# A change to a kernel

A Trainium2 kernel in Tile. Each change is traced through the code before it is run; then its result is given, and at the end why.

## The inputs

From the reference program:

~~~python
D_MODEL = 1024
BATCH = 1
SEQ = 2048
DEPTH = 1
GLA_HEADS = 4
GLA_DK = 64
GLA_DV = 128
GLA_QK_WIDTH = GLA_HEADS * GLA_DK
GLA_WIDTH = GLA_HEADS * GLA_DV
GATE_RANK = 16
GATE_NORMALIZER = 16.0
CHUNK = 64
CONV_WIDTH = D_MODEL // 2
CONV_GROUPS = 8
CONV_K = 3
MIX_WIDTH = GLA_WIDTH + CONV_WIDTH
D_FF = int(math.ceil(8 * D_MODEL / 3 / 256) * 256)
NORM_EPS = 1e-6
COL_Q = GLA_QK_WIDTH
COL_K = GLA_QK_WIDTH
COL_V = GLA_WIDTH
COL_G = GLA_WIDTH
COL_A = GATE_RANK
COL_CB = CONV_WIDTH
COL_CC = CONV_WIDTH
COL_CH = CONV_WIDTH
IN_COLS = COL_Q + COL_K + COL_V + COL_G + COL_A + COL_CB + COL_CC + COL_CH
kernel_name = "hymba_gla_shortconv_block"
_drawn_inputs = setup_inputs
def setup_inputs(seed: int = 0) -> dict:
    key = jax.random.key(seed)
    ks = jax.random.split(key, 16)
    f32 = jnp.float32
    n = lambda k, shape, scale: (jax.random.normal(k, shape, f32) * scale)
    return {
        "x": n(ks[0], (BATCH, SEQ, D_MODEL), 1.0),
        "norm1_g": 1.0 + n(ks[1], (DEPTH, D_MODEL), 0.02),
        "w_in": n(ks[2], (DEPTH, D_MODEL, IN_COLS), D_MODEL ** -0.5),
        "w_gate_up": n(ks[3], (DEPTH, GATE_RANK, GLA_QK_WIDTH), GATE_RANK ** -0.5),
        "b_gate": n(ks[4], (DEPTH, GLA_QK_WIDTH), 0.01),
        "gla_norm_g": 1.0 + n(ks[5], (DEPTH, GLA_DV), 0.02),
        "conv_w": n(ks[6], (DEPTH, CONV_K, CONV_WIDTH), CONV_K ** -0.5),
        "w_out": n(ks[7], (DEPTH, MIX_WIDTH, D_MODEL), MIX_WIDTH ** -0.5),
        "norm2_g": 1.0 + n(ks[8], (DEPTH, D_MODEL), 0.02),
        "w_ffn_gate": n(ks[9], (DEPTH, D_MODEL, D_FF), D_MODEL ** -0.5),
        "w_ffn_up": n(ks[10], (DEPTH, D_MODEL, D_FF), D_MODEL ** -0.5),
        "w_ffn_down": n(ks[11], (DEPTH, D_FF, D_MODEL), D_FF ** -0.5),
        "norm_f_g": 1.0 + n(ks[12], (D_MODEL,), 0.02),
    }
def setup_inputs(seed=0):
    import zlib
    import numpy as np
    out = dict(_drawn_inputs(seed))
    spreads = {}
    factors = {'b_gate': 8.0, 'gla_norm_g': 6.834, 'norm2_g': 4.98, 'norm_f_g': 2.887}
    for name, (base, spread) in spreads.items():
        noise = np.random.default_rng([zlib.crc32(name.encode()), seed]).standard_normal(out[name].shape)
        drawn = base * np.exp(spread * noise) if base else spread * noise
        out[name] = __import__('jax').numpy.asarray(drawn.astype(out[name].dtype))
    for name, factor in factors.items():
        out[name] = (out[name] * factor).astype(out[name].dtype)
    return out
~~~

## The kernel

This version passes the check below. Parts that the changes do not touch are left out, as marked.

~~~python
from contextlib import ExitStack, contextmanager
from collections import deque
from functools import partial
from itertools import chain
import concourse.bass as bass
import concourse.tile as tile
from concourse import mybir
from concourse._compat import with_exitstack
from concourse.masks import make_identity
F32 = mybir.dt.float32
F32R = mybir.dt.float32r
U32 = mybir.dt.uint32
# ... lines 13 to 17 left out
P = 128
D = 1024
SEQ = 2048
PB = 512
NB = SEQ // PB
KD = D // P
PT = PB // P
HEADS = 4
# ... lines 26 to 28 left out
LAST_GROUP = GROUPS[-1]
# ... lines 30 to 37 left out
C_G1, C_G2, C_GF, C_BG, C_GN, C_CW = 0, 8, 16, 24, 26, 27
N_SMALL = 39
@with_exitstack
def tile_hymba_block(ctx, tc, x, xt, win, wa, wgu, wout, wffn, wdown, wdown_first, small, out):
    nc = tc.nc
    act, dve, pool, pe = nc.scalar, nc.vector, nc.gpsimd, nc.tensor
    def pool_of(name, bufs, **kw):
        return ctx.enter_context(tc.tile_pool(name=name, bufs=bufs, **kw))
# ... lines 46 to 54 left out
    mixer = mixing.enter_context(tc.tile_pool(name="mixer", bufs=1))
    mtiny = mixing.enter_context(tc.tile_pool(name="mtiny", bufs=2))
    bx = [mixing.enter_context(tc.tile_pool(name="bx", bufs=11)), None]
    ident = const.tile([P, P], F32, name="ident")
# ... lines 59 to 77 left out
    carry = mixer.tile([P, HEADS, P], F32, name="carry")
# ... lines 79 to 87 left out
    s_kq, s_d, s_v, s_g = scratch("sk", 4), scratch("sd", 2), scratch("sv", 4), scratch("sg", 4)
# ... lines 89 to 99 left out
        for half in range(2)
    ]
    s_h2 = {n: [dram.tile([P, PB], F32, name=f"sf{n}_{k}") for k in range(4)] for n in LATER}
    s_h2p = {
        n: [made_ahead(f"sh{n}_{k}", n) for k in range(4)] for _, n in PRODUCTS
    }
    s_h1 = {
        n: [made_ahead(f"si{n}_{k}", n) for k in range(4)] for _, n in PRODUCTS
    }
    def col(c):
        return sml[:, c : c + 1]
    def bank(name="mm"):
        return ps.tile([P, PB], F32, name=name, tag="mm")
    def tt(name):
        return tp.tile([P, PB], F32, name=name, tag="t")
    def bt(name, shape=(P, PB)):
        return bx[0].tile(list(shape), F32, name=name, tag="b")
    def load(dst, src):
        return nc.sync.dma_start(dst, src)
    def store(dst, src):
        return nc.sync.dma_start(dst, src)
    last_hi, last_lo, raw_loads = [], [], []
    last_out = []
    unit_splits, unsplit = [], []
    @contextmanager
    def behind(marks):
        with ExitStack() as stack:
            for m in marks:
                stack.enter_context(tc.issue_after(m.ins))
            yield
    tails, late, ordered = {}, [], []
    def queued(eng, issue):
        with behind([tails[eng]] if eng in tails else []):
            tails[eng] = issue()
        return tails[eng]
    def catch_up():
        while late:
            last_lo[:] = [queued(dve, late.pop(0))]
    def split_in_order(src, hi, lo, gain=None):
        scale = 1.0 if gain is None else gain
        last_hi[:] = [queued(act, lambda: act.activation(hi, src, AF.Copy, scale=scale))]
        catch_up()
        top = hi.bitcast(F32)
        if gain is None:
            late.append(lambda: dve.tensor_tensor(lo, src, top, ALU.subtract))
        else:
            late.append(
                lambda: dve.scalar_tensor_tensor(lo, src, gain, top, ALU.mult, ALU.subtract)
# ... lines 148 to 159 left out
    def newton(y, v, l, y0):
        dve.tensor_tensor(l, y0, y0, ALU.mult)
        dve.scalar_tensor_tensor(l, l, -0.5, v, ALU.mult, ALU.mult)
        dve.scalar_tensor_tensor(y, l, 1.5, y0, ALU.add, ALU.mult)
    def column_rstd(ssq, n, rb=None):
        rb = ssq if rb is None else rb
        tot = bank("tot")
# ... lines 167 to 169 left out
    def position_rstd(n, *sums, into=()):
        s, rb = bank("rs"), bank("rb_ps")
        tot, v, l = [s[:, i * PT : (i + 1) * PT] for i in range(3)]
        y = tiny.tile([P, PT], F32, name="py", tag="py")[:]
        for t in range(PT):
            for i, ssq in enumerate(sums):
# ... lines 176 to 179 left out
        dve.tensor_scalar(v, tot, 1.0 / n, EPS, ALU.mult, ALU.add)
        rsqrt_by_exponent(v, l, y)
        rep = bt("rep", (P, PT, P))
        last_rep[:] = [
            dve.tensor_copy(rep[:], y.rearrange("p (t c) -> p t c", c=1).to_broadcast([P, PT, P]))
        ]
        for dst in (rb, *into):
            for t in range(PT):
                pe.transpose(dst[:, t * P : (t + 1) * P], rep[:, t, :], ident[:])
        return rb
    def rsqrt_by_exponent(v, l, y):
        li = l.bitcast(I32)
        dve.tensor_scalar(li, v.bitcast(I32), 1, None, ALU.arith_shift_right)
        dve.tensor_scalar(y.bitcast(I32), li, -1, 0x5F3759DF, ALU.mult, ALU.add)
        for _ in range(3):
            dve.tensor_tensor(l, v, y, ALU.mult)
            dve.scalar_tensor_tensor(l, l, -0.5, y, ALU.mult, ALU.mult)
            dve.scalar_tensor_tensor(y, l, 1.5, y, ALU.add, ALU.mult)
    last_rep = []
    def finish_rstd(v, tot, n, rb=None):
        l, y0 = bt("l"), bt("y0")
        act.activation(l[:], tot[:], AF.Ln, bias=eps[:], scale=1.0 / n)
        act.activation(y0[:], l[:], AF.Exp, scale=-0.5)
        dve.tensor_scalar(v[:], tot[:], 1.0 / n, EPS, ALU.mult, ALU.add)
        newton((v if rb is None else rb)[:], v[:], l[:], y0[:])
    background = []
    pace, ahead, hurry = [0], [], []
    def step():
        while background:
            try:
                next(background[0])
                return
            except StopIteration:
                background.pop(0)
    def tick():
        pace[0] += 1
        if pace[0] % 2 == 0 or hurry:
# ... lines 217 to 235 stand in the diff
    def split_op(src):
        o = opp.tile([P, 2, PB], F32R, name="op", tag="op")
        split(src, o[:, 0, :], o[:, 1, :])
        return o
    def no_operands():
        return {b: [] for _, b in PRODUCTS}
    def combine(src, g, rb, put):
        order = [kj for k in range(4) for kj in ((k, 0), (k, 1), (k + 4, 1), (k + 4, 0))]
        ahead = deque()
        def fetch():
            if order:
                k, j = order.pop(0)
                h = bt("h")
                load(h[:], src(k, j))
                ahead.append((k, j, h))
        def quad():
            k, j, h = ahead.popleft()
            fetch()
            return scaled(col(g + k), rb[j], h)
        fetch()
        fetch()
        for k in range(4):
            b11 = quad()
            put("B11", k, b11)
            yield
            b12, t1 = quad(), bt("t1")
            pool.tensor_tensor(t1[:], b12[:], b11[:], ALU.subtract)
            put("T1", k, t1)
            yield
            b22 = quad()
            pool.tensor_tensor(t1[:], b22[:], t1[:], ALU.subtract)
            put("T2", k, t1)
            yield
            pool.tensor_tensor(b12[:], b22[:], b12[:], ALU.subtract)
            put("T3", k, b12)
            yield
            b21 = quad()
            put("B21", k, b21)
            yield
            pool.tensor_tensor(t1[:], b21[:], t1[:], ALU.subtract)
            put("T4", k, t1)
            yield
            put("B22", k, b22)
            yield
    halves = []
    def weight_quarter(src):
# ... lines 282 to 284 left out
        else:
            h = wqp.tile([P, 2, PB], F32R, name="wq", tag="wq")
            if n == PB // 2:
                halves.append(h[:, :, n:])
            h = h[:, :, 0:n]
        split(src, h[:, 0, :], h[:, 1, :])
        catch_up()
        return h
    def raw_weights(src):
        n = src.shape[-1]
        raw = rawp.tile([P, 4 * PB], F32, name="raw", tag="raw")[:, 0 : 4 * n]
        raw = raw.rearrange("p (a n) -> p a n", a=4)
        raw_loads.append(load(raw, src))
        return raw
    def unit_weights(src, raw=None, between=()):
        raw = raw_weights(src) if raw is None else raw
        between = iter(between)
        def others():
            for job in next(between, ()):
                job()
        n = src.shape[-1]
        a11, a12, a22, a21 = [raw[:, i, :] for i in range(4)]
        s1 = rawp.tile([P, PB], F32, name="s1", tag="s1", bufs=1)[:, 0:n]
        w = {"A11": weight_quarter(a11)}
        pool.tensor_tensor(s1, a21, a22, ALU.add)
# ... lines 310 to 312 left out
        others()
        w["S2"] = weight_quarter(a11)
        others()
        w["A12"] = weight_quarter(a12)
        others()
        w["S3"] = weight_quarter(a21)
        others()
        pool.tensor_tensor(a12, a12, a11, ALU.subtract)
        w["S4"] = weight_quarter(a12)
        others()
        w["A22"] = weight_quarter(a22)
        others()
# ... lines 325 to 334 left out
    def unit(src, ops, into=None, onto=None, raw=None, between=()):
        w = unit_weights(src, raw, between)
        if ordered:
            catch_up()
            ordered.clear()
        unit_splits[:] = last_hi + last_lo
        with behind(unit_splits):
            for y, o in unsplit:
                split(y[:], o[:, 0, :], o[:, 1, :])
        unsplit.clear()
        def mul(i, o=None):
            first = o is None
            o = bank() if first else o
            n, m = PRODUCTS[i]
            for k in range(len(ops[m])):
                product_step(o, w[n], ops[m], k, first)
            tick()
            return o
        def plus(t, o):
            dve.tensor_tensor(t[:], o[:], t[:], ALU.add)
            return t
        def copied(name, o, at):
            if onto is not None:
                return plus(onto[at], o)
            t = tt(name) if into is None else into[at]
            last_out[:] = [act.activation(t[:], o[:], AF.Copy)]
            return t
        oa = mul(0)
        c11 = copied("c11", oa, (0, 0))
        ob = mul(1)
        c22 = copied("c22", ob, (1, 1))
        mul(2, oa)
        c12 = copied("c12", oa, (0, 1))
        plus(c11, mul(3))
        mul(4, oa)
        plus(c22, oa)
        mul(5, ob)
        plus(c12, ob)
        mul(6, oa)
        if into is not None or onto is not None:
            copied("c21", oa, (1, 0))
        return [(0, 0, c11, False), (1, 1, c22, False), (0, 1, c12, False), (1, 0, oa, True)]
    def settled(c, in_psum):
        if not in_psum:
            return c
        s = tt("c11")
        act.activation(s[:], c[:], AF.Copy)
        return s
    last_silu = []
    def silu(c, in_psum):
# ... lines 385 to 419 stand in the diff
        h, raw_op, rows, w = {}, {}, {}, {}
        for j in range(2):
            for k in range(KD):
                if j:
                    h[k, j] = bt("h")
                elif k < 4:
                    h[k, j] = tiny.tile(
                        [P, PB], F32, name="h", tag=("ssx0", "ssx1", "rb", "rb")[k],
# ... lines 428 to 431 left out
        def fetch_x(k, j):
            load(h[k, j][:], xt[j, :, k, :])
        def fetch_w(i):
            load(w_raw[:, i, :], win[0][:, i, :])
        def fetch_rows(b, t):
            rows[b, t] = opp.tile([P, 2 * PB], F32, name="xr", tag="op")
            r0 = b * PB + t * P
            load(rows[b, t][:], x[r0 : r0 + P, :])
# ... lines 440 to 471 stand in the diff
            split(src, w[n][:, 0, :], w[n][:, 1, :])
        def operand(k, j):
            x = raw_op[k, j] = opp.tile([P, 2, PB], F32R, name="op", tag="op")
            split_in_order(h[k, j][:], x[:, 0, :], x[:, 1, :], col(C_G1 + k))
        def square(b, t):
            if b not in squares:
                squares[b] = mtiny.tile([P, PT, 2], F32, name="ssq", tag="ssq")
            r = rows[b, t][:]
            queued(
                act,
                lambda: act.activation(
                    r, r, AF.Square, accum_out=squares[b][:, t, 0:1]
                ),
            )
        def first_estimate(b):
            v, l, y = [mtiny.tile([P, PT], F32, name=n, tag=n) for n in ("msq", "rl", "ry")]
            ssq = squares[b][:, :, 0]
            queued(
                dve, lambda: dve.tensor_scalar(v[:], ssq, 1.0 / D, EPS, ALU.mult, ALU.add)
            )
            queued(act, lambda: act.activation(l[:], v[:], AF.Ln))
            queued(act, lambda: act.activation(y[:], l[:], AF.Exp, scale=-0.5))
            return v, l, y
        def spread(v, l, y):
            for f in (
                lambda: dve.tensor_tensor(l[:], y[:], y[:], ALU.mult),
                lambda: dve.scalar_tensor_tensor(l[:], l[:], -0.5, v[:], ALU.mult, ALU.mult),
                lambda: dve.scalar_tensor_tensor(v[:], l[:], 1.5, y[:], ALU.add, ALU.mult),
            ):
                queued(dve, f)
            rep = bt("rep", (P, PT, P))
            for t in range(PT):
                queued(
                    dve,
                    lambda: dve.tensor_copy(
                        rep[:, t, :], v[:, t : t + 1].to_broadcast([P, P])
                    ),
                )
            return rep
        def turn(rep, mark):
            rb = bank("rb_ps")
            with behind([mark]):
                for t in range(PT):
                    done = pe.transpose(rb[:, t * P : (t + 1) * P], rep[:, t, :], ident[:])
            return rb, done
# ... lines 517 to 534 stand in the diff
        def final(n, k, y):
            o = opp.tile([P, 2, PB], F32R, name="op", tag="op")
            ops[n].append(o)
            split(y[:], o[:, 0, :], o[:, 1, :])
        def made(n):
            for k in range(4):
                b11, b12, b21, b22 = h[k, 0], h[k, 1], h[k + 4, 0], h[k + 4, 1]
                y, a, b = {
                    "B11": (b11, None, None), "B21": (b21, None, None), "B22": (b22, None, None),
                    "T1": (b11, b12, b11), "T2": (b11, b22, b11), "T3": (b12, b22, b12),
                    "T4": (b11, b21, b11),
                }[n]
# ... lines 547 to 553 stand in the diff
            pe.matmul(acc[:], q[:, 1, c], x[:, 0, :], start=False, stop=False)
            return pe.matmul(acc[:], q[:, 0, c], x[:, 1, :], start=False, stop=last)
        def column(k, j):
            for r in range(2):
                if k == 0:
                    o[0, r, j] = bank()
# ... lines 560 to 652 stand in the diff
        return y
    def gate_weights():
        raw = bt("wa", (P, KD, 32))
        load(raw[:], wa)
        top = wa_sb[:, 0 : 12 * 32].rearrange("p (k e c) -> p k e c", e=6, c=16)
        low = wa_sb[:, 12 * 32 : 20 * 32].rearrange("p (k e c) -> p k e c", e=4, c=16)
        r0, r1 = raw[:, 0:4, 0:16], raw[:, 4:8, 0:16]
        with behind(unit_splits):
            split(r0, top[:, :, 2, :], top[:, :, 3, :])
            split(r0, top[:, :, 4, :], top[:, :, 5, :])
            split(r1, low[:, :, 2, :], low[:, :, 3, :])
        yield
    def h1_ahead():
        def put(n, k, h):
            if n in WHOLE:
                store(s_h1[n][k][:], h[:])
                return
            hi, lo = [bx[0].tile([P, PB], F32R, name=e, tag="b") for e in ("hi", "lo")]
            split(h[:], hi[:], lo[:])
# ... lines 672 to 679 stand in the diff
        for _, n in PRODUCTS:
            ops[n] = [(load_whole if n in WHOLE else load_pair)(p) for p in src[n]]
        return ops
    def load_whole(src):
        o = opp.tile([P, 2, PB], F32R, name="op", tag="op")
        load(o[:, 1, :].bitcast(F32), src[:])
        split(o[:, 1, :].bitcast(F32), o[:, 0, :], o[:, 1, :])
        return o
    def load_pair(src):
        o = opp.tile([P, 2, PB], F32R, name="op", tag="op")
        load(o[:].bitcast(F32), src[:])
        return o
    def second_factor():
        low = slice(64, 96)
        factor = carry.rearrange("p h c -> p (h c)")
# ... lines 695 to 699 left out
        dve.memset(carry[:], 0.0)
    def gate(half, ops):
        a = bank("a_ps")
        names = "B11", "T1", "B21", "B22"
        for n in names:
            for k in range(4):
                q = {"B11": 3 * k + 1, "T1": 3 * k, "B21": 2 * k + 13, "B22": 2 * k + 12}[n]
                w = wa_sb[:, 32 * q : 32 * q + P]
                for e in range(2):
                    pe.matmul(
                        a[:], w, ops[n][k][:, e, :], start=(n, k, e) == ("B11", 0, 0),
                        stop=n == "B22" and k == 3 and e == 1, skip_group_check=True,
                    )
        stacks = []
        if half == 0:
            second_factor()
        for j in range(2):
            stack = bx[0].tile([96, PB], F32R, name="a_sb", tag="b")
            r, low = [slice(32 * n, 32 * n + 32) for n in (j, 1 - j)]
            act.activation(stack[r, :], a[r, :], AF.Copy)
            act.activation(stack[64:96, :], a[r, :], AF.Copy)
            dve.tensor_tensor(stack[low, :], a[r, :], stack[r, :].bitcast(F32), ALU.subtract)
            stacks.append(stack)
        yield
        for j in range(2):
            small = decays[2 * half + j] = [
                mtiny.tile([P, 2, PT], F32, name=n, tag=n, bufs=4) for n in ("em", "dn", "el")
            ]
            for i in range(2):
                z = bank("z")
                pe.matmul(
                    z[:], wgu_sb[:, i * P : (i + 1) * P], stacks[j][:], start=True, stop=True
                )
                forget_gate(2 * half + j, i, z, *small)
                yield
    def forget_gate(b, i, z, em, dn, el):
        bg = col(C_BG + i)
        t1, t2 = bt("g1"), bt("g2")
        act.activation(t1[:], z[:], AF.Abs, bias=bg)
        dve.tensor_scalar(t2[:], z[:], bg, 0.0, ALU.add, ALU.min)
# ... lines 740 to 742 left out
        for t in range(PT):
            s = slice(t * P, (t + 1) * P)
            dve.tensor_tensor_scan(t1[:, s], ones[:], t2[:, s], 0.0, ALU.mult, ALU.add)
        bs = t1.rearrange("p (a b) -> p a b", b=P)
        dd = t2.rearrange("p (a b) -> p a b", b=P)
        act.activation(em[:, i, :], bs[:, :, 63], AF.Exp, scale=1.0 / 16.0)
        dve.tensor_tensor(dd, bs, bs[:, :, 63:64].to_broadcast([P, PT, P]), ALU.subtract)
        act.activation(el[:, i, :], dd[:, :, P - 1], AF.Exp, scale=1.0 / 16.0)
        dve.tensor_tensor(dn[:, i, :], em[:, i, :], el[:, i, :], ALU.mult)
        store(s_d[b][i][:], t2[:])
# ... lines 753 to 764 stand in the diff
        for i0 in (0, 2):
            for r, j, c, p in next(units):
                store(s_g[2 * half + j][i0 + r][:], silu(c, p)[:])
        background.append(gla_half(half))
        for i0 in (0, 2):
            cc = {(r, j): settled(c, p) for r, j, c, p in next(units)}
            ch = {(r, j): c for r, j, c, _ in next(units)}
            for r in range(2):
                i = i0 + r
                left = halo[:, i, :]
                for j in range(2):
                    s = tp.tile([P, PB + 2], F32, name="u", tag="t")
                    dve.tensor_tensor(s[:, 2:], ch[r, j][:], cc[r, j][:], ALU.mult)
# ... lines 778 to 780 left out
                    act.activation(y[:], s[:, 0:PB], AF.Copy, scale=col(C_CW + i))
                    for n in (1, 2):
                        dve.scalar_tensor_tensor(
                            y[:], s[:, n : n + PB], col(C_CW + 4 * n + i), y[:], ALU.mult, ALU.add
# ... lines 785 to 787 left out
            for r, j, c, _ in next(units):
                y = cc[r, j]
                dve.tensor_tensor(y[:], c[:], y[:], ALU.mult)
                hi = tp.tile([P, PB], F32R, name="hi", tag="t")
                split(y[:], hi[:], y[:].bitcast(F32R))
                dst = s_mix[2 * half + j][i0 + r]
                store(dst[:, 0, :], hi[:].bitcast(F32))
                store(dst[:, 1, :], y[:])
    def gla_half(half):
        chunks = [(b, t) for b in (2 * half, 2 * half + 1) for t in range(PT)]
        with tc.issue_after(last_silu[0].ins):
            tables = act.preload_act_table_set("natural_log_exp_and_others")
        with tc.issue_after(tables.ins):
            nxt = gla_load(*chunks[0])
        o = None
        for n, (b, t) in enumerate(chunks):
            cur = nxt
            s = gla_scores(b, t, *cur)
            yield
            if o is not None:
                gla_finish(*chunks[n - 1], *o)
                yield
            if n + 1 < len(chunks):
                nxt = gla_load(*chunks[n + 1])
            o = gla_outputs(b, t, *s)
            yield
        gla_finish(b, t, *o)
        done.add((b, t))
        yield
    decays = {}
    done = set()
    def gla_load(b, t):
        s = slice(t * P, (t + 1) * P)
        kq, e, vt, g = [bt(n, (P, 4, P)) for n in ("kq", "ee", "vt", "gt")]
        for dst, src in ((kq, s_kq[b]), (e[:, 2:4, :], s_d[b]), (vt, s_v[b]), (g, s_g[b])):
            for i, r in enumerate(src):
                load(dst[:, i, :], r[:, s])
        act.activation(e[:, 0:2, :], e[:, 2:4, :], AF.Exp, scale=-1.0 / 16.0)
        act.activation(e[:, 2:4, :], e[:, 2:4, :], AF.Exp, scale=1.0 / 16.0)
        dve.tensor_tensor(kq[:, 0:2, :], kq[:, 0:2, :], e[:, 0:2, :], ALU.mult)
        dve.scalar_tensor_tensor(
            kq[:, 2:4, :], kq[:, 2:4, :], 0.125, e[:, 2:4, :], ALU.mult, ALU.mult
        )
        return kq, e, vt, g
    def gla_scores(b, t, kq, kt, v, g):
        sc = [ps.tile([P, 2, P], F32, name="sc", tag="mm") for _ in range(2)]
# ... lines 834 to 841 left out
        for i in range(2):
            pe.transpose(kt_ps[:, i, :], kq[:, i, :], ident[:])
        v_ps = ps.tile([P, HEADS, P], F32, name="v_ps", tag="mm")
        for h in range(HEADS):
            pe.transpose(v_ps[:, h, :], v[:, h, :], ident[:])
        act.activation(kt[:, 0:2, :], kt_ps[:], AF.Copy)
        act.activation(v[:], v_ps[:], AF.Copy)
        if b or t:
            em = decays[b][0]
            for h in range(HEADS):
                i, r = h // 2, slice(64 * (h % 2), 64 * (h % 2) + 64)
                act.activation(carry[r, h, :], state[i][r, :], AF.Copy, scale=em[r, i, t : t + 1])
        return kq, kt, v, g
    def gla_outputs(b, t, kq, kt, v, g):
        first = b == 0 and t == 0
        _, dn, el = decays[b]
        o = ps.tile([P, HEADS, P], F32, name="o_ps", tag="mm")
        for h in range(HEADS):
            pe.matmul(o[:, h, :], scores[:, h, :], v[:, h, :], start=True, stop=first)
            if not first:
                pe.matmul(o[:, h, :], kq[:, 2 + h // 2, :], carry[:, h, :], start=False, stop=True)
        if b < NB - 1 or t < PT - 1:
# ... lines 864 to 870 left out
            for i in range(2):
                last = el[:, i, t : t + 1]
                if first:
                    dve.tensor_scalar(state[i][:], kv[:, i, :], last, None, ALU.mult)
                else:
                    kvs = mtiny.tile([P, P], F32, name="kvs", tag="kvs", bufs=1)
                    dve.tensor_scalar(kvs[:], kv[:, i, :], last, None, ALU.mult)
# ... lines 878 to 880 left out
        ssq, l, y0 = [mtiny.tile([P, HEADS], F32, name=n, tag=n) for n in ("hsq", "hl", "hy")]
# ... lines 882 to 898 left out
    def plain_weights(src, n):
        raw = rawp.tile([P, 4, PB], F32, name="raw", tag="raw")
# ... lines 901 to 916 left out
    def out_proj(half, ops, ahead=None, rest=None):
        ssq = []
# ... lines 919 to 955 left out
    def h2_first(ssq, ops):
        for _ in range(6):
            yield
        rb = []
        for j in range(2):
            rb.append(tiny.tile([P, PB], F32, name="rb2", tag="rb"))
# ... lines 962 to 969 left out
    def h2_rest(ops):
        hs = deque()
        order = [(n, k) for n in LATER[:-1] for k in range(4)]
        def fetch():
            if order:
                n, k = order.pop(0)
                h = bt("h")
                load(h[:], s_h2[n][k][:])
                hs.append((n, h))
        for _ in range(4):
# ... lines 980 to 993 left out
        rb = []
# ... lines 995 to 1005 left out
        ops, loads = no_operands(), raw_loads[-2]
        for _, n in PRODUCTS:
# ... lines 1008 to 1042 left out
    def ffn_down(half):
# ... lines 1044 to 1046 left out
        for u, m0 in enumerate(GROUPS):
            ms = range(m0, m0 + (3 if u else 2))
            last = m0 == LAST_GROUP
            if last:
                drain_background()
            raw = None
            if u:
                raw = raw_weights(wdown[4 * u - 4])
# ... lines 1055 to 1063 left out
            for d0 in range(0, KD, 2):
# ... lines 1065 to 1077 left out
                xs = []
                if u < 3:
                    for d in (d0, d0 + 1):
                        xs.append((y[d, u - 1], bt("x1")))
                        load(xs[-1][1][:], s_x1[2 * half + u - 1][d][:])
                if last and half and d0 == KD - 2:
# ... lines 1084 to 1086 left out
                unit(src, ops, onto=onto, raw=None if d0 else raw)
                for r, j in ((0, 0), (1, 1), (0, 1), (1, 0)):
                    yy = onto[r, j]
                    if last and half:
                        sum_squares(ssq[j], yy, j not in begun)
                        begun.add(j)
                    elif last:
                        store(s_x1[2 * half + j][d0 + r][:], yy)
                for yy, x1 in xs:
                    pool.tensor_tensor(yy, x1[:], yy, ALU.add)
        if half == 0:
            ahead[:] = [finish_later(half)]
    def finish_later(half):
        for j in range(2):
            ssq = tiny.tile([P, PB], F32, name="ssx0", tag="ssx0", bufs=1)
            for d in range(KD):
                y = bt("y")
                load(y[:], s_x1[2 * half + j][d][:])
                yield
                sum_squares(ssq, y[:], d == 0)
            yield
            rb = position_rstd(D, ssq)
            for d in range(KD):
                y = bt("y")
                load(y[:], s_x1[2 * half + j][d][:])
                yield
                dve.scalar_tensor_tensor(y[:], y[:], col(C_GF + d), rb[:], ALU.mult, ALU.mult)
                store(out[2 * half + j, :, d, :], y[:])
    def last_unit(src, ops, b12, y, ssq):
        raw = raw_weights(src)
        w = [weight_quarter(raw[:, i, :]) for i in (0, 1, 3, 2)]
        columns = (ops["B11"], ops["B21"]), (b12, ops["B22"])
        def gain(d, j):
            return act.activation(y[d, j], y[d, j], AF.Copy, scale=col(C_GF + d))
        totals = [bank("rs") for _ in range(2)]
        def add_up(j, ssq, first):
            for t in range(PT):
# ... lines 1124 to 1127 left out
        def factors(j):
            v, y0 = [tiny.tile([P, PT], F32, name="py", tag="py") for _ in range(2)]
            l = totals[j][:, PT : 2 * PT]
            dve.tensor_scalar(v[:], totals[j][:, 0:PT], 1.0 / D, EPS, ALU.mult, ALU.add)
            rsqrt(v[:], v[:], l, y0[:])
            rep = bt("rep", (P, PT, P))
            c = v.rearrange("p (t c) -> p t c", c=1)
            last_rep[:] = [dve.tensor_copy(rep[:], c.to_broadcast([P, PT, P]))]
            return rep
        def spread(j, rep):
            rb = bank("rb_ps")
            for t in range(PT):
                turned = pe.transpose(rb[:, t * P : (t + 1) * P], rep[:, t, :], ident[:])
            act.activation(ssq[j][:], rb[:], AF.Copy)
            return rb, turned
        def scale(j, d, rb):
            eng, by = (dve, rb) if rb is not None else (pool, ssq[j])
            eng.tensor_tensor(y[d, j], y[d, j], by[:], ALU.mult)
            store(out[2 + j, :, d, :], y[d, j])
        for d in range(KD - 2):
# ... lines 1148 to 1152 left out
        for j in range(2):
            for r in range(2):
                o = bank()
                for i in range(2):
                    with ExitStack() as stack:
                        if j or r or i:
                            stack.enter_context(tc.issue_after(done.ins))
                        if j and r and i:
                            rb, done = spread(0, rep)
# ... lines 1162 to 1170 left out
                yy = y[KD - 2 + r, j]
                added = dve.tensor_tensor(yy, o[:], yy, ALU.add)
                q[j] = tt("q")
                with tc.issue_after(tables.ins):
                    act.activation(q[j][:], yy, AF.Square)
                gain(KD - 2 + r, j)
                if not r:
                    pool.tensor_tensor(ssq[j][:], ssq[j][:], q[j][:], ALU.add)
                if j and not r:
                    add_up(0, ssq[0], True)
                    add_up(0, q[0], False)
                    rep = factors(0)
        for d in (4, 7):
            with tc.issue_after(added.ins):
                scale(0, d, rb)
        add_up(1, q[1], False)
        rep = factors(1)
        rb1, _ = spread(1, rep)
        for d in range(KD):
            scale(1, d, None if d in (2, 5) else rb1)
    act.preload_act_table_set("natural_log_exp_and_others")
    ops, raw, between = opening()
# ... lines 1193 to 1201 stand in the diff
    drain_background(lambda: len(background) < 2)
    ops = load_pairs(s_h1)
    background.append(gate(1, ops))
    in_proj(1, ops)
    drain_background(lambda: (1, PT - 1) in done)
    ssq = out_proj(0, build_mix(0))
    drain_background(lambda: (3, PT - 1) in done)
    h2 = no_operands()
    ssq = out_proj(1, build_mix(1), h2_first(ssq, h2), h2_rest(h2))
    ahead.append(h2_ahead(ssq))
    mixing.close()
    bx[:] = [
        ctx.enter_context(tc.tile_pool(name=n, bufs=bufs, reuse_waits="tile"))
        for n, bufs in (("fx", 11), ("fo", 3))
    ]
    for half in range(2):
# ... lines 1218 to 1220 left out
    for _ in ahead[0]:
        pass
_INS = ["x", "xt", "win", "wa", "wgu", "wout", "wffn", "wdown", "wdown_first", "small"]
_OUTS = [((NB, P, KD, PB), "float32")]
def _layout(i):
# ... lines 1226 to 1233 left out
    def unit(m, c0, c1):
        t0, t1 = tiles(m, c0), tiles(m, c1)
        quads = [t0[:4], t0[4:], t1[4:], t1[:4]]
        return np.stack(quads).transpose(2, 0, 1, 3).reshape(P, 4, PB)
    win = [unit(w, s, s + P) for s in (k, q, v, v + 256, g, g + 256)]
    for i0 in (0, 256):
        win += [unit(w, s + i0, s + i0 + P) for s in (cc, ch, cb)]
    wa = np.zeros((P, KD, 32), w.dtype)
    wa[:, :, :16] = w[:, a : a + 16].reshape(KD, P, 16).transpose(1, 0, 2)
    wgu = np.zeros((4, 32, 256), w.dtype)
    wgu[:, :16] = np.asarray(i["w_gate_up"])[0]
    wg, wu = np.asarray(i["w_ffn_gate"])[0], np.asarray(i["w_ffn_up"])[0]
    ff = []
    for m in range(NF // 2):
        ff += [unit(s, 2 * m * P, (2 * m + 1) * P) for s in (wg, wu)]
    def stream(m, n, group):
        t = np.stack([tiles(m, d * P) for d in range(KD)])
        t = t.reshape(KD // group, group, -1, P, P).transpose(0, 2, 1, 3, 4).reshape(n, 16, P, P)
        return t.transpose(0, 2, 1, 3).reshape(n, P, 4, PB)
    wd = np.asarray(i["w_ffn_down"])[0]
    def down(m0, n):
        us = []
        for d0 in range(0, KD, 2):
            t0, t1 = [tiles(wd, (d0 + e) * P)[2 * m0 : 2 * (m0 + n)] for e in range(2)]
            us.append(np.stack([t0[0::2], t0[1::2], t1[1::2], t1[0::2]]))
# ... lines 1259 to 1269 left out
    return {
        "x": c(x),
        "xt": c(x.reshape(NB, PB, KD, P).transpose(0, 3, 2, 1)),
        "win": c(np.stack(win)),
        "wa": wa,
        "wgu": wgu.reshape(P, 256),
# ... lines 1276 to 1281 left out
def kernel(**inputs):
# ... lines 1283 to 1285 left out
    from concourse import mybir as _mybir
    from concourse.bass_utils import run_bass_kernel_spmd as _run
# ... lines 1288 to 1290 left out
    for name in _INS:
        a = given[name]
        arrays[f"in_{name}_dram"] = a
        args.append(
            nc.dram_tensor(
# ... lines 1296 to 1298 left out
    for i, (shape, dtype) in enumerate(_OUTS):
        dt = _mybir.dt.from_np(_np.dtype(dtype))
        args.append(nc.dram_tensor(f"out_{i}_dram", shape, dt, kind="ExternalOutput").ap())
# ... lines 1302 to 1306 left out
~~~

## The check

Each version is built for the chip and then run in the instruction-level simulator with its race detector on. The run must end, and the outputs must be finite and agree with the reference within bounds. A version can fail by a data race, a semaphore race, a deadlock, NaN or inf, wrong values, a read of memory that it has not written, or a refusal by the build. The simulator fills memory that was never written with NaN and refuses most reads of bytes that still belong to an earlier tile. Tile gives a tile its slot at its first write; tiles of one tag take their slots in the order in which the code first writes them, while other ready work may be reordered; a deadlock over slots is found when the kernel is built.

## Change 1, to the kernel above

~~~diff
--- before.py
+++ after.py
@@ -217,19 +217,9 @@
             step()
         elif ahead and pace[0] % 4 == 1:
             next(ahead[0], None)
-    def in_turn(one, *others):
-        for other in others:
-            for _ in other:
-                yield
-                if next(one, True) is None:
-                    yield
-        yield from one
     def unhurried():
         hurry.clear()
         yield
-    def pause(n):
-        for _ in range(n):
-            yield
     def drain_background(until=lambda: False):
         while background and not until():
             step()
@@ -385,35 +375,18 @@
         s = tt("sg") if in_psum else c
         last_silu[:] = [act.activation(s[:], c[:], AF.Silu)]
         return s
-    def row_stats(b):
-        ssq = mtiny.tile([P, PT, 2], F32, name="ssq", tag="ssq")
-        def fetch(t):
-            xs = [bt("xn") for _ in range(2)]
-            for e, xn in enumerate(xs):
-                r0 = b * PB + t * P
-                load(xn[:], x[r0 : r0 + P, e * PB : (e + 1) * PB])
-            return xs
-        nxt = fetch(0)
-        yield
-        for t in range(PT):
-            xs = nxt
-            if t + 1 < PT:
-                nxt = fetch(t + 1)
-            with behind(last_out or unit_splits):
-                for e, xn in enumerate(xs):
-                    act.activation(xn[:], xn[:], AF.Square, accum_out=ssq[:, t, e : e + 1])
-            yield
-        dve.tensor_tensor(ssq[:, :, 0], ssq[:, :, 0], ssq[:, :, 1], ALU.add)
-        squares[b] = ssq
-    def rows_rstd(ssq):
+    def rows_rstd(ssq, rb):
         v, l, y = [mtiny.tile([P, PT], F32, name=n, tag=n) for n in ("msq", "rl", "ry")]
         dve.tensor_scalar(v[:], ssq, 1.0 / D, EPS, ALU.mult, ALU.add)
         rsqrt_by_exponent(v[:], l[:], y[:])
-        rb_ps, rep = bank("rb_ps"), bt("rep", (P, PT, P))
+        rep = bt("rep", (P, PT, P))
         for t in range(PT):
             dve.tensor_copy(rep[:, t, :], y[:, t : t + 1].to_broadcast([P, P]))
-            pe.transpose(rb_ps[:, t * P : (t + 1) * P], rep[:, t, :], ident[:])
-        return rb_ps
+        yield
+        rb.append(bank("rb_ps"))
+        for t in range(PT):
+            pe.transpose(rb[0][:, t * P : (t + 1) * P], rep[:, t, :], ident[:])
+        yield
     rbs, squares = {}, {}
     def opening():
         w_raw = rawp.tile([P, 4, PB], F32, name="raw", tag="raw")
@@ -440,32 +413,18 @@
         warm = bank("warm")
         for _ in range(12):
             pe.matmul(warm[:, 0:P], ones[:], ones[:], start=True, stop=True)
-        fetch_w(0)
-        fetch_x(0, 0)
-        fetch_w(3)
-        for k in (1, 2, 3):
-            fetch_x(k, 0)
-        fetch_w(1)
-        fetch_x(4, 0)
-        fetch_w(2)
-        fetch_x(5, 0)
-        for t in (0, 1):
-            fetch_rows(0, t)
-        for k in (6, 7):
-            fetch_x(k, 0)
-        for t in (2, 3):
-            fetch_rows(0, t)
-        for k in range(KD):
+        for what, i in (
+            (fetch_w, 0), (fetch_x, (0, 0)), (fetch_w, 3), (fetch_x, (1, 0)), (fetch_x, (2, 0)),
+            (fetch_w, 1), (fetch_rows, (0, 0)), (fetch_x, (3, 0)), (fetch_w, 2),
+            (fetch_x, (4, 0)), (fetch_rows, (0, 1)), (fetch_x, (5, 0)), (fetch_rows, (0, 2)),
+            (fetch_x, (6, 0)), (fetch_x, (7, 0)), (fetch_x, (0, 1)), (fetch_rows, (0, 3)),
+        ):
+            what(*i) if isinstance(i, tuple) else what(i)
+        for k in range(1, KD):
             fetch_x(k, 1)
-        raw = raw_weights(win[1])
+        raws = {1: raw_weights(win[1])}
         for t in range(PT):
             fetch_rows(1, t)
-        raw2 = raw_weights(win[2])
-        for i in range(6):
-            load(
-                carry[16 * i : 16 * i + 16, 0:2, :],
-                wgu[0:16, :].rearrange("p (h c) -> p h c", c=P),
-            )
         ordered.append(True)
         def weight(n, src):
             w[n] = wqp.tile([P, 2, PB], F32R, name="wq", tag="wq")
@@ -517,18 +476,18 @@
         def keep(b, rb):
             rbs[b] = bt("rb")
             queued(act, lambda: act.activation(rbs[b][:], rb[:], AF.Copy))
-        def normed(k, j):
+        def normed(k, j, rb):
             y = h[k, j][:]
             queued(
                 dve,
                 lambda: dve.scalar_tensor_tensor(
-                    y, y, col(C_G1 + k), rbs[j][:], ALU.mult, ALU.mult
+                    y, y, col(C_G1 + k), rb[:], ALU.mult, ALU.mult
                 ),
             )
-        def out(o, dst, j):
+        def out(o, dst, j, r):
             c = tt("c")
             queued(dve, lambda: dve.tensor_tensor(c[:], o[:], rbs[j][:], ALU.mult))
-            store(dst[:], c[:])
+            store(dst[0][j][dst[1] + r][:], c[:])
         def difference(y, a, b):
             queued(dve, lambda: dve.tensor_tensor(y[:], a[:], b[:], ALU.subtract))
         ops = no_operands()
@@ -547,7 +506,7 @@
                 if a is not None:
                     difference(y, a, b)
                 final(n, k, y)
-        o = {(u, r, j): None for u in range(2) for j in range(2) for r in range(2)}
+        o = {}
         def step3(acc, q, k, x, first, last):
             c = slice(k % 4 * P, (k % 4 + 1) * P)
             pe.matmul(acc[:], q[:, 0, c], x[:, 0, :], start=first, stop=False)
@@ -560,93 +519,113 @@
                 q = w[(("A11", "A12"), ("A21", "A22"))[r][k // 4]]
                 last = step3(o[0, r, j], q, k, raw_op[k, j], k == 0, k == KD - 1)
             return last
+        def second(u, j, i):
+            for r in range(2):
+                if i == 0:
+                    o[u, r, j] = bank()
+                q = w[(("A11", "A12"), ("A21", "A22"))[r][i]]
+                for k in range(4 * i, 4 * i + 4):
+                    last = step3(o[u, r, j], q, k, raw_op[k, j], k == 0, k == KD - 1)
+            return last
+        def outs(u, j):
+            for r in range(2):
+                out(o[u, r, j], ((s_kq, 0), (s_kq, 2), (s_v, 0))[u], j, r)
+        def weights(u, *names):
+            for n in names:
+                weight(n, raws[u][:, ("A11", "A12", "A22", "A21").index(n), :])
         weight("A11", w_raw[:, 0, :])
         operand(0, 0)
         weight("A21", w_raw[:, 3, :])
-        for k in (1, 2, 3):
-            operand(k, 0)
+        operand(1, 0)
+        operand(2, 0)
         weight("A12", w_raw[:, 1, :])
+        square(0, 0)
+        operand(3, 0)
+        weight("A22", w_raw[:, 2, :])
         operand(4, 0)
-        weight("A22", w_raw[:, 2, :])
+        square(0, 1)
         operand(5, 0)
-        square(0, 0)
-        square(0, 1)
+        square(0, 2)
         operand(6, 0)
         operand(7, 0)
-        square(0, 2)
+        operand(0, 1)
         square(0, 3)
         catch_up()
         for k in range(KD):
             column(k, 0)
-        operand(0, 1)
         est = first_estimate(0)
         operand(1, 1)
         operand(2, 1)
         rep = spread(*est)
         catch_up()
-        for k in range(3):
+        for k in range(2):
             mark = column(k, 1)
-        rb, turned = turn(rep, mark)
-        operand(3, 1)
-        keep(0, rb)
-        operand(4, 1)
-        operand(5, 1)
-        normed(0, 0)
-        operand(6, 1)
-        normed(1, 0)
-        operand(7, 1)
+        rb0, turned = turn(rep, mark)
+        for k in range(3, KD):
+            operand(k, 1)
         catch_up()
         with behind([turned]):
-            for k in range(3, KD):
+            for k in range(2, KD):
                 column(k, 1)
-        normed(2, 0)
-        out(o[0, 0, 0], s_kq[0][0], 0)
-        normed(3, 0)
-        out(o[0, 1, 0], s_kq[0][1], 0)
-        for n, i in (("A11", 0), ("A21", 3)):
-            weight(n, raw[:, i, :])
+        weights(1, "A11", "A21")
+        catch_up()
+        keep(0, rb0)
+        for k in range(KD):
+            normed(k, 0, rb0)
+        outs(0, 0)
+        for t in range(PT):
+            square(1, t)
+        weights(1, "A12", "A22")
+        for t in range(PT):
+            fetch_rows(2, t)
+        est = first_estimate(1)
         made("B11")
-        square(1, 0)
-        square(1, 1)
-        for n, i in (("A12", 1), ("A22", 2)):
-            weight(n, raw[:, i, :])
-        square(1, 2)
-        square(1, 3)
-        for k in range(4, KD):
-            normed(k, 0)
-        est = first_estimate(1)
         catch_up()
         rep = spread(*est)
-        def second(j, i):
-            for r in range(2):
-                if i == 0:
-                    o[1, r, j] = bank()
-                q = w[(("A11", "A12"), ("A21", "A22"))[r][i]]
-                for k in range(4 * i, 4 * i + 4):
-                    last = step3(o[1, r, j], q, k, raw_op[k, j], k == 0, k == KD - 1)
-            return last
-        rb, turned = turn(rep, second(0, 0))
-        keep(1, rb)
+        rb1, turned = turn(rep, second(1, 0, 0))
+        keep(1, rb1)
         with behind([turned]):
             for j, i in ((0, 1), (1, 0), (1, 1)):
-                second(j, i)
-        for k in range(4):
-            normed(k, 1)
-        for r in range(2):
-            out(o[0, r, 1], s_kq[1][r], 1)
-        for k in range(4, KD):
-            normed(k, 1)
+                second(1, j, i)
+        for t in range(PT):
+            square(2, t)
+        raws[2] = raw_weights(win[2])
+        for i in range(6):
+            load(
+                carry[16 * i : 16 * i + 16, 0:2, :],
+                wgu[0:16, :].rearrange("p (h c) -> p h c", c=P),
+            )
+        for t in range(PT):
+            fetch_rows(3, t)
+        for k in range(KD):
+            normed(k, 1, rb1)
+        outs(0, 1)
         made("T1")
+        catch_up()
+        outs(1, 0)
+        weights(2, "A11", "A21")
+        catch_up()
+        for t in range(PT):
+            square(3, t)
+        second(2, 0, 0)
+        weights(2, "A12", "A22")
+        catch_up()
+        outs(1, 1)
+        raw3 = raw_weights(win[3])
+        made("T2")
+        catch_up()
+        for j, i in ((0, 1), (1, 0), (1, 1)):
+            second(2, j, i)
+        made("B21")
+        catch_up()
+        outs(2, 0)
+        made("T3")
         between = [
-            [partial(made, "T2")],
-            [partial(out, o[1, r, 0], s_kq[0][2 + r], 0) for r in range(2)],
-            [partial(made, "B21")],
-            [partial(out, o[1, r, 1], s_kq[1][2 + r], 1) for r in range(2)]
-            + [partial(made, "T3")],
-            [partial(made, "B22")],
+            [],
+            [partial(made, "B22"), partial(outs, 2, 1)],
             [partial(made, "T4")],
         ]
-        return ops, raw2, between
+        return ops, raw3, between
     def scaled(g, rb, h, into=None):
         y = h if into is None else into
         dve.scalar_tensor_tensor(y[:], h[:], g, rb[:], ALU.mult, ALU.mult)
@@ -672,8 +651,9 @@
             for e, y in enumerate((hi, lo)):
                 store(s_h1[n][k][:, e, :], y[:].bitcast(F32))
         for b in (2, 3):
-            rbs[b] = rows_rstd(squares[b][:, :, 0])
-            yield
+            rb = []
+            yield from rows_rstd(squares[b][:, :, 0], rb)
+            rbs[b] = rb[0]
         yield from combine(lambda k, j: xt[2 + j, :, k, :], C_G1, (rbs[2], rbs[3]), put)
     def load_pairs(src):
         ops = no_operands()
@@ -753,12 +733,12 @@
     def in_proj(half, ops, raw=None, between=()):
         def units():
             if half == 0:
-                yield unit(win[2], ops, raw=raw, between=between)
-            for u in range(0 if half else 3, 12):
+                yield unit(win[3], ops, raw=raw, between=between)
+            for u in range(0 if half else 4, 12):
                 yield unit(win[u], ops)
         units = units()
         for dst, i0 in ((s_kq, 0), (s_kq, 2), (s_v, 0), (s_v, 2)):
-            if half == 0 and dst is s_kq:
+            if half == 0 and (dst is s_kq or i0 == 0):
                 continue
             for r, j, c, p in next(units):
                 store(dst[2 * half + j][i0 + r][:], settled(c, p)[:])
@@ -1193,9 +1173,7 @@
     hurry.append(True)
     background.extend(
         [
-            pause(1), gate_weights(), pause(5), in_turn(gate(0, ops), row_stats(2), row_stats(3)),
-            unhurried(),
-            h1_ahead(),
+            gate_weights(), gate(0, ops), unhurried(), h1_ahead(),
         ]
     )
     in_proj(0, ops, raw, between)
~~~

### Trace

1. Hunks in order.
   - `in_turn` and `pause` go.
   - `row_stats` goes. `rows_rstd` becomes a generator that takes its `rb_ps` bank one yield later.
   - The opening loads are reordered. `raw2` moves down, and `raws` is a dict.
   - `normed` takes the reciprocal tile as an argument. `out` indexes a (scratch, offset) pair.
   - `o` starts empty. `second(u, j, i)`, `outs` and `weights` are new.
   - Rows of blocks 2 and 3 go through `opp` (tag "op") and `square`.
   - `win[2]` is done directly like `win[1]`. `raw3` and a shorter `between` are returned.
   - `h1_ahead` uses `yield from`.
   - `in_proj` starts at `win[3]`, skips `(s_v, 0)` for half 0 and runs from 4.
   - The background list shrinks.

2. Removed names. The only printed use of `in_turn`, `row_stats` and `pause` is the old background list, which is replaced. `squares[2]` and `squares[3]` now come from `square(2,t)` and `square(3,t)`. The old code summed two 512-wide halves into column 0. The new one squares a whole 1024-wide row with `accum_out=squares[b][:, t, 0:1]`. `rows_rstd(squares[b][:, :, 0], rb)` reads column 0 only, so the unwritten column 1 is never read.

3. `ssq` has `mtiny` bufs=2 and four tiles. The tile of block 2 needs block 0's slot, whose last reader is `first_estimate(0)`, far earlier. Block 3 needs block 1's, last read by `first_estimate(1)`, traced before `square(2,t)`. Tiles 2 and 3 then stay until `h1_ahead`, and no further "ssq" tile appears in `mtiny`. No wait closes on itself.

4. Load list. `fetch_w` gets 0, 3, 1, 2. `fetch_x` gets (0..7, 0) and (0, 1), then `range(1, KD)` for j=1. Rows (0, 0..3) are all there. Tuples are unpacked and integers passed whole. Every `h[k, j]` has its load before `operand(k, j)`.

5. Do the "op" slots deadlock? The pool's size is left out, but the units need 7 × 4 = 28 operands at once, so it is at least 28. First writes in order:
   - rows 0 and rows 1 (8), `raw_op` (16): 24.
   - rows 2: 28.
   - B11 (4): rows 0 were released by `square(0,t)`.
   - rows 3: rows 1 were released by `square(1,t)`, before `first_estimate(1)`.
   - T1: rows 2 released by `square(2,t)`, traced earlier.
   - T2: rows 3 released by `square(3,t)`. Live: 16 + 12 = 28.
   - B21: follows all of `second(2, ...)`, which ends `raw_op`.
   - T3, B22 and T4 bring it to 28.

   Each release is traced ahead of the write that needs it, so 28 suffices.

6. Late low halves. `split_in_order` puts the low subtraction into `late`, so a consumer traced before `catch_up` would read unwritten bytes, and a `normed` traced before it would change the source.
   - `column(k, 0)`: `catch_up()` stands just before.
   - `column(0,1)` and `column(1,1)`: operands 0 to 2 are flushed after `spread`.
   - `column(2..7, 1)`: flushed after operands 3..7.
   - `normed(k, 0)`: after `weights(1, "A11", "A21")` and `catch_up()`.
   - `second(1, 0, 1)`: needs A12 and A22 of unit 1. `made("B11")` and its `catch_up()` flush them.
   - `normed(k, 1, rb1)`: nothing pending from h.
   - `second(2,0,0)`: A11 and A21 flushed. `second(2,0,1)`: A12 and A22 flushed before `outs(1, 1)`.

   `raw3` may take the slot of `raws[1]`, whose low halves are already traced, and `raws[2]` that of `w_raw`.

7. Names in `w`. `weights(1, ...)` overwrites "A11" only after all eight `column(k, 1)`. `weights(2, ...)` does so after the four `second(1, ...)` calls. The index tuple ("A11", "A12", "A22", "A21") matches the quads `t0[:4], t0[4:], t1[4:], t1[:4]`. For k=0, r=0 the weight is A11, columns 0:128. For k=5, r=1 it is A22, columns 128:256. For k=7 the stop flag is set.

8. In-place combinations. T1: b11 = b12−b11. T2: b11 = b22−b11. T3: b12 = b22−b12. T4: b11 = b21−b11. The new order B11, T1, T2, B21, T3, B22, T4 keeps T2 before T4 and leaves b21 and b22 untouched. T3's last low half reads `h[3, 1]`, which nothing alters afterwards.

9. PSUM. The trn2 memory has eight banks per the Trainium skill's "PSUM — Partial Sum Buffer"; the pool's count is left out. Tiles in order: warm, four `o[0]`, `rb0`, `o[1,0,0]`, `o[1,1,0]` make 8. `rb1` can take warm's bank. `o[1, r, 1]` can take the banks of `o[0, r, 0]`, released by `outs(0, 0)`, traced earlier. Live then: `o[0,·,1]`, four `o[1]`, `rb1` = 7, with `rb0` free after `normed(7, 0, rb0)`. `o[2, r, 0]` follows `outs(0, 1)` and `outs(1, 0)`. `o[2, r, 1]` follows `outs(1, 1)`. `o[2, r, 1]` is drained by `outs(2, 1)` in `between`, before `mul(0)`. No circle is visible.

10. Operand legality. `normed` now has one PSUM input (`rb[:]`) with SBUF `y` and a pointer scalar. `out` also has one PSUM input. The same skill page allows one PSUM tensor input per VectorE instruction. `keep` reads `rb0` on ScalarE while VectorE may read it too. A collision is possible in hardware, but Tile serializes two engines on one bank of one tensor.

11. "b" slots, bufs 11: eight `h[k, 1]`, `rep`, `rbs[0]`, second `rep` = 11. `rbs[1]` takes the first `rep`, freed by `turn`. Afterwards `wa` comes in the first tick of the unit, when `made` has read all h and `outs` all of `rbs`. That closes.

12. Forced order. The ACT chain has `keep(0, rb0)` after `weights(1, "A11", "A21")`. Those weights might wait for unit 0's weight slots, freed by `column(3..7, 1)`. These need operands already ahead on ACT and DVE, not `keep`. The turn waits on `column(1, 1)` and on `rep`. In the code, `fetch_rows(2)` comes behind the stores of `outs(0, 0)`. These need DVE work that needs no row of block 2. `square(2,t)` comes after. No cycle.

13. Destinations. `outs(2, j)` writes `s_v[j][0 + r]`, and `in_proj` half 0 skips `s_kq` and `(s_v, 0)`. Its first unit is `win[3]` (v+256) with `raw3`, landing in `(s_v, 2)`. Then 4.. feed `s_g`. Half 1 runs 0..11 with no skip.

14. `between` has three entries. `unit_weights` calls `others()` at least five times in the printed lines, all before `mul(0)`, so B22 and T4 exist when `product_step` reads them.

15. Background. `gate_weights` runs at the first tick and `gate` at the second. The splits into `wa_sb` are traced before `gate`'s matmuls, and the `carry` loads of wgu before `second_factor`. All four operand groups that `gate` reads exist. In `h1_ahead`, `rb[0]` is filled before `rbs[b] = rb[0]`, since `yield from` runs the generator out. `drain_background(lambda: len(background) < 2)` still ends `h1_ahead` before `load_pairs(s_h1)`.

16. Weighing. No fault was found in values, coverage or ordering. The riskiest new access is the longer life of `raw_op` across `second(2, ...)` against the "op" slots. `square(3, t)`, placed before `made("T2")`, closes it at 28. The left-out pool sizes of `rawp`, `wqp`, `ps` and `tp` leave a small chance of a slot deadlock. The forecast is that the version passes.

Verdict before the run: it passes the check (chance of passing: 85 in 100).

### Result

The version passed the check. It also gave the right result on a Trainium2 chip.

## Why change 1 passed

A near version read memory that it had not written, or went out of bounds:

~~~text
RuntimeError: Attempt to read data for sbuf tensor carry_106 (id: 14) accessed memory that's uninitialized
~~~

From that version to this one:

~~~diff
--- before.py
+++ after.py
@@ -218,17 +218,7 @@
         elif ahead and pace[0] % 4 == 1:
             next(ahead[0], None)
-    def in_turn(one, *others):
-        for other in others:
-            for _ in other:
-                yield
-                if next(one, True) is None:
-                    yield
-        yield from one
     def unhurried():
         hurry.clear()
         yield
-    def pause(n):
-        for _ in range(n):
-            yield
     def drain_background(until=lambda: False):
         while background and not until():
@@ -386,24 +376,4 @@
         last_silu[:] = [act.activation(s[:], c[:], AF.Silu)]
         return s
-    def row_stats(b):
-        ssq = mtiny.tile([P, PT, 2], F32, name="ssq", tag="ssq")
-        def fetch(t):
-            xs = [bt("xn") for _ in range(2)]
-            for e, xn in enumerate(xs):
-                r0 = b * PB + t * P
-                load(xn[:], x[r0 : r0 + P, e * PB : (e + 1) * PB])
-            return xs
-        nxt = fetch(0)
-        yield
-        for t in range(PT):
-            xs = nxt
-            if t + 1 < PT:
-                nxt = fetch(t + 1)
-            with behind(last_out or unit_splits):
-                for e, xn in enumerate(xs):
-                    act.activation(xn[:], xn[:], AF.Square, accum_out=ssq[:, t, e : e + 1])
-            yield
-        dve.tensor_tensor(ssq[:, :, 0], ssq[:, :, 0], ssq[:, :, 1], ALU.add)
-        squares[b] = ssq
     def rows_rstd(ssq, rb):
         v, l, y = [mtiny.tile([P, PT], F32, name=n, tag=n) for n in ("msq", "rl", "ry")]
@@ -621,4 +591,9 @@
             square(2, t)
         raws[2] = raw_weights(win[2])
+        for i in range(6):
+            load(
+                carry[16 * i : 16 * i + 16, 0:2, :],
+                wgu[0:16, :].rearrange("p (h c) -> p h c", c=P),
+            )
         for t in range(PT):
             fetch_rows(3, t)
~~~

The opening of the passing version drops the `wgu` loads from their old place after `raw2 = raw_weights(win[2])`. They return after `raws[2] = raw_weights(win[2])`: six loads into `carry[16 * i : 16 * i + 16, 0:2, :]`, covering partitions 0 to 95 and 256 columns. `gate` calls `second_factor()` for half 0, which takes `factor = carry.rearrange("p h c -> p (h c)")` and only at the end runs `dve.memset(carry[:], 0.0)`. Nothing else printed writes `carry` before that. `opening()` is traced in full before the background holding `gate(0, ops)` starts, so the loads come first in program order and Tile orders the read after them.

The near version lacks exactly these loads and failed with "sbuf tensor carry_106 ... accessed memory that's uninitialized". The reader is likely `second_factor`, whose middle lines are left out; the message names only the tensor. The deciding rule comes from the check: the simulator refuses most reads of memory never written, this one included. Tile orders accesses that exist; it cannot supply a missing write.

Holding the operands longer is the other risk. At the tightest points 28 "op" tiles are live, and each later first write follows the trace of the release it needs. The passed build settles that no slot cycle arose.

The trace in hindsight. The forecast was right. The clause in step 15, "the `carry` loads of wgu before `second_factor`", decides the point that the near version broke. It is stated in half a sentence, without counting the 96 partitions or asking for another writer, and step 16 ranks the "op" slots as riskiest instead. The counts of 28 operands, 8 banks and 11 "b" tiles recompute. Steps 5, 6, 9 and 11 leaned on pool sizes or slot assignments in left-out lines, and step 15 on the unseen middle of `second_factor`. The result settles the doubts about `rawp`, `wqp`, `ps` and `tp` for this version: the build found no deadlock.

To carry over. When a change rewrites a sequence of loads, list every removed load and find where its destination is written again before its first reader, especially a tile such as `carry` that briefly serves as staging under another purpose.
